# A change to a kernel

A Trainium2 kernel in raw Bass. Each change is traced through the code before it is run; then its result is given, and at the end why.

## The inputs

From the reference program:

~~~python
D_MODEL = 1024
BATCH = 1
SEQ = 256
DEPTH = 2
GRID_W = 64
CTX_LEN = 256
HEAD_DIM = 64
ATTN_SCALE = HEAD_DIM ** -0.5
BLOCK = 128
N_MIX_HEADS = D_MODEL // HEAD_DIM
A_HEADS = N_MIX_HEADS // 2
A_KV_HEADS = A_HEADS // 4
A_WINDOW = 128
B_HEADS = N_MIX_HEADS - A_HEADS
NA_KH_MAX = 8
NA_KW = 16
NA_QCOLS = 16
NA_KCOLS = 32
C_HEADS = D_MODEL // (2 * HEAD_DIM)
C_VDIM = 2 * HEAD_DIM
ROPE_THETA = 10000.0
ROPE_AXIS_DIM = HEAD_DIM // 2
FF_DIM = 256 * math.ceil(8 * D_MODEL / (3 * 256))
N_EXPERTS = 8
TOP_K = 2
EXPERT_FF = 7 * D_MODEL // 2
LN_EPS = 1e-5
N_EVEN = (DEPTH + 1) // 2
N_ODD = DEPTH // 2
DN_ALPHA = (2 * DEPTH) ** 0.25
DN_BETA = (8 * DEPTH) ** -0.25
MASK_VALUE = -1e30
A_Q = A_HEADS * HEAD_DIM
A_KV = A_KV_HEADS * HEAD_DIM
B_W = B_HEADS * HEAD_DIM
AB_SPLITS = [A_Q, A_Q + A_KV, A_Q + 2 * A_KV, A_Q + 2 * A_KV + B_W, A_Q + 2 * A_KV + 2 * B_W]
AB_IN = A_Q + 2 * A_KV + 3 * B_W
AB_OUT = A_Q + B_W
C_QK = C_HEADS * 2 * HEAD_DIM
~~~

The reference program's inputs, by name, type and shape:

~~~text
x: float32 [1, 256, 1024]
c: float32 [1, 1024]
ctx: float32 [1, 256, 1024]
c_ctx: float32 [1024]
w_mod: float32 [2, 1024, 6144]
b_mod: float32 [2, 6144]
ln_g: float32 [2, 2, 1024]
ln_b: float32 [2, 2, 1024]
w_in_ab: float32 [1, 1024, 2304]
w_out_ab: float32 [1, 1024, 1024]
sink_a: float32 [1, 8]
rpb_b: float32 [1, 8, 15, 31]
w_in_c: float32 [1, 1024, 3072]
w_out_c: float32 [1, 1024, 1024]
lam_c: float32 [1, 4, 64]
subln_c: float32 [1, 128]
w_ffn_up: float32 [1, 1024, 5632]
w_ffn_down: float32 [1, 2816, 1024]
w_router: float32 [1, 1024, 8]
w_exp_up: float32 [1, 8, 1024, 7168]
w_exp_down: float32 [1, 8, 3584, 1024]
~~~

## The kernel

This version passes the check below. Parts that the changes do not touch are left out, as marked.

~~~python
import math
from contextlib import ExitStack
import numpy as np
import concourse.bass as bass
from concourse import mybir
F32 = mybir.dt.float32
F32R = mybir.dt.float32r
U32 = mybir.dt.uint32
I32 = mybir.dt.int32
ALU = mybir.AluOpType
ACT = mybir.ActivationFunctionType
AX = mybir.AxisListType
P = 128
D = 1024
KT = D // P
# ... lines 16 to 19 left out
DEPTH = 2
HD = 64
GRID_W = 64
ROWS = SEQ // GRID_W
# ... lines 24 to 30 left out
FF = 2816
FT = FF // P
DU = 1 + (FT - 2) // 4
# ... lines 34 to 38 left out
SCALE = HD ** -0.5
MASK = -1e30 / SCALE
LAM_INIT = 0.8 - 0.6 * math.exp(-0.3)
CW = 2048
MOD_UNITS = 12
MQ = 4
MOD_PRE, MOD_ATT0, MOD_ATT = 2, 4, 4
SUMMED = (2, 3, 8, 9, 10, 11)
LANE = 32
RING = 4
MRING = 8
DR = 2 * ROWS - 1
# ... lines 51 to 58 stand in the diff
PARTS = SEQ // LANE
NC = NE * PARTS
# ... lines 61 to 67 left out
def shape_constants():
    cn = np.zeros((P, C_ALL), np.float32)
# ... lines 70 to 80 left out
    inv = np.float32(10000.0) ** (-np.arange(0, half, 2, dtype=np.float32) / np.float32(half))
    ar = (t // GRID_W).astype(np.float32)[:, None] * inv
    ac = (t % GRID_W).astype(np.float32)[:, None] * inv
    ang = np.concatenate([ar, ar, ac, ac], -1).astype(np.float32)
    ang = np.concatenate([ang, ang], -1).T
    cn[:, C_COS:C_COS + SEQ] = np.cos(ang)
# ... lines 87 to 94 stand in the diff
    cm[:, M_TRI:M_TRI + P] = np.triu(np.ones((P, P), np.float32), 1)
    cm[:, M_IOTA:M_I32] = np.arange(M_I32 - M_IOTA, dtype=np.float32)
    cm[:, M_I32:M_I32 + P] = np.arange(P) % LANE
    cm[:, M_ONE:M_ONE + P] = 1.0
    cm[:, M_SUM:M_SUM + LANE] = np.tile(np.eye(LANE, dtype=np.float32), (P // LANE, 1))
    c = np.arange(NC)
# ... lines 101 to 117 left out
def trunk(nc, x, ctx_in, vecs, consts, item_consts, w_mod, ln_g, ln_b, w_in_ab, w_out_ab, sink_a, rpb, w_in_c,
          w_out_c, lam_c, subln, w_up, w_down, w_router, w_eup, w_edown, out):
    ctx = ExitStack()
    with ctx:
        base = 16512
        def sb(name, shape, dt, off):
            return nc.alloc_sbuf_tensor_at(name, shape, dt, offset=base + off)
        def sem(name):
            return ctx.enter_context(nc.semaphore(name))
        K = 1024
# ... lines 128 to 134 left out
        CN = sb("CN", [P, C_ALL], F32, 112 * K)
# ... lines 136 to 138 left out
        VT = sb("VT", [P, 160], F32, o); o += 640
        ST = sb("ST", [P, KT, LANE], F32, o); o += 1024
        MODC = sb("MODC", [P, DEPTH, 48, 2], F32, o); o += 768
        SINK = sb("SINK", [P, A_HEADS], F32, o); o += 32
        LAMP = sb("LAMP", [P, 4 * HD], F32, o); o += 1024
        SUBC = sb("SUBC", [P, 1], F32, o); o += 32
        SM = sb("SM", [P, 384], F32, o); o += 1536
        IDX = sb("IDX", [P, 2, 8], U32, o); o += 64
        R0 = 125 * K
# ... lines 148 to 150 left out
        RAWF = sb("RAWF", [P, 2, CW], F32, R0 + 16 * K)
# ... lines 152 to 154 left out
        BIAS = sb("BIAS", [P, 2, B_HEADS, SEQ], F32, R0 + 42 * K)
        V1 = sb("V1", [P, BLK, D], F32, R0 + 32 * K)
        TQ = sb("TQ", [P, P], F32, R0 + 48 * K)
# ... lines 158 to 168 stand in the diff
        OSBX = sb("OSBX", [P, D], F32, R0 + 52 * K)
        VR = sb("VR", [112, P], F32, R0 + 62 * K)
        VRN = sb("VRN", [48, P], F32, R0 + 62 * K + 512)
        ZP = sb("ZP", [B_HEADS * DR, ZL + 1], F32, R0 + 64 * K)
        GT = sb("GT", [P, FT, TOK], F32, R0)
        GH = sb("GH", [P, 2, 4, TOK], F32R, R0 + 44 * K)
        GL = sb("GL", [P, 2, 4, TOK], F32R, 16 * K)
        T = sb("T", [P, 2, 512], F32, R0 + 60 * K)
# ... lines 177 to 247 left out
        BACKR = sb("BACKR", [P, NS, 2 * P], F32R, 112 * K + 512)
# ... lines 249 to 265 left out
        CM = sb("CM", [P, CM_ALL], F32, R0 + 60 * K)
# ... lines 267 to 281 left out
        ACC = [sb(f"ACC{i}", [P, 512], F32, at) for i, at in enumerate((108 * K, 110 * K, R0 + 82624, o))]
# ... lines 283 to 288 left out
        SU = lambda g: SM[:, 32 + (g % 2) * 4:36 + (g % 2) * 4]
# ... lines 290 to 294 left out
        SS = lambda q: SM[:, 256 + 16 * q:264 + 16 * q]
# ... lines 296 to 314 left out
        MODF = SM[:, 352:368].rearrange("p (g k) -> p g k", g=2)
        GW = SM[:, 224:240].rearrange("p (b e) -> p b e", b=2)
        SLOTW = lambda n: SM[:, 368 + n:369 + n]
        PS = ctx.enter_context(nc.psum_tensor("PS", [P, 8, 512], F32))
        fbias = nc.dram_tensor("bias_rows", [B_HEADS * DR, GRID_W, ZL], F32, kind="Internal").ap()
        ident = CN[:, C_ID:C_ID + P]
# ... lines 321 to 343 stand in the diff
            steps = {"in": {i: [4 * 2 + i - 1] for i in range(1, 9)},
                     "down": {1: [32], 2: [33], 3: [34, 35], 4: [36, 37], 5: [38, 39]},
# ... lines 346 to 364 left out
        units = [(nh, u, 2 if u == 0 else 4, 0 if u == 0 else 4 * u - 2) for nh in range(2) for u in range(DU)]
        for nh, u, nk, k0 in units:
            rows = w_down[0][k0 * P:(k0 + nk) * P, nh * 512:(nh + 1) * 512]
            chunks.append(("h" if u == 0 else "m", rows.rearrange("(k p) n -> p k n", p=P)))
        C_IN1 = len(chunks)
# ... lines 370 to 398 left out
        def raw(kind, c):
            if (kind, c) in early:
                return RAWF[:, c, :]
            return RAW[:, pos[kind, c] % RING, :]
# ... lines 403 to 420 left out
        s_modused = sem("mod_chunk_used")
# ... lines 422 to 425 left out
        s_khalf = sem("first_contraction_half_used")
        s_fold = sem("norm_rows_folded")
# ... lines 428 to 435 stand in the diff
        s_zero = sem("zero_tile_ready")
        s_zp = sem("bias_pad_zeroed")
# ... lines 438 to 470 left out
        s_yread = sem("sublayer_out_read")
# ... lines 472 to 478 left out
        s_mul = sem("ffn_product_done")
# ... lines 480 to 486 left out
        s_prod = sem("up_product_in_psum")
# ... lines 488 to 574 left out
        y_read = [0, 8, 16, 20]
# ... lines 576 to 610 left out
        PROD, QW = 7, CW // 2
        NPROD = PROD * (FT // 2 - 1)
# ... lines 613 to 759 left out
        def _(sp):
# ... lines 761 to 833 left out
            sp.dma_start(LNR3[:, 0, :], ln_g[1, 1].partition_broadcast(P)).then_inc(s_lnr3, 16)
            sp.dma_start(LNR3[:, 1, :], ln_b[1, 1].partition_broadcast(P)).then_inc(s_lnr3, 16)
            for n, (b, half) in enumerate(((2, 0), (2, 1), (3, 0), (3, 1))):
                cols = slice(half * 512, (half + 1) * 512)
                sp.wait_ge(s_fin, n + 1)
                sp.dma_start(out[0, (b - 2) * P:(b - 1) * P, cols], X[:, b, cols]).then_inc(s_out, 16)
            sp.wait_ge(s_out, 64)
        @block.gpsimd
        def _(gp):
            gp.memset(ZP[:, :], 0.0).then_inc(s_zp, 1)
            gp.memset(ZERO[:, :], 0.0).then_inc(s_zero, 1)
            gp.memset(ST[:, :, 2:LANE], 0.0).then_inc(s_stz, 1)
            gp.dma_start(SINK[:, :], sink_a[0].partition_broadcast(P)).then_inc(s_small, 16)
            gp.dma_start(LAMP[:, :], lam_c[0].rearrange("a b -> (a b)").partition_broadcast(P)).then_inc(s_small, 16)
            gp.dma_start(SUBC[:, :], subln[0].rearrange("(p o) -> p o", o=1)).then_inc(s_small, 16)
            gp.wait_ge(s_zp, 1)
            for h in range(B_HEADS):
                gp.dma_start(ZP[h * DR:(h + 1) * DR, GRID_W - NKW:GRID_W - NKW + DC],
# ... lines 852 to 857 stand in the diff
            fb = fbias.rearrange("(h r) c z -> r h (c z)", h=B_HEADS)
            for r in range(ROWS):
                for kr in range(ROWS):
                    src = fb[kr - r + ROWS - 1][:, GRID_W - 1:GRID_W - 1 + GRID_W * (ZL - 1)]
                    src = src.rearrange("h (c y) -> c h y", y=ZL - 1)[:, :, 0:GRID_W]
                    p0 = (r % 2) * GRID_W
# ... lines 864 to 869 stand in the diff
                    gp.wait_ge(s_ln, ln_before[p])
                gp.dma_start(LNR[:, 0, :], ln_g[p // 2, p % 2].partition_broadcast(P)).then_inc(s_lnr, 16)
                gp.dma_start(LNR[:, 1, :], ln_b[p // 2, p % 2].partition_broadcast(P)).then_inc(s_lnr, 16)
                if p == 2:
                    gp.dma_start(CM[:, :], item_consts).then_inc(s_cm, 16)
                    gp.memset(WR[:, :, :], 0.0).then_inc(s_wz, 1)
                    gp.wait_ge(s_wz, 1)
                    gp.dma_start(WR[:, :, 0:NE], w_router[0].rearrange("(k p) e -> p k e", p=P)).then_inc(s_wr, 16)
            gp.wait_ge(s_lnr, 96)
            gp.wait_ge(s_xh, ln_before[2] + 2)
            gp.wait_ge(s_hps, h_before[3] + 4)
            gp.tensor_tensor(X[:, 3, :], X[:, 3, :], LNR[:, 0, :], ALU.mult).then_inc(s_gpx, 1)
            gp.wait_ge(s_sel, 1)
            gp.wait_ge(*small_used(0, "u", LEAD - 1, 3, 0))
            for part in (0, 1, 3):
                gp.memset(ACC[part][:, :], 0.0).then_inc(s_ini, 1)
            gp.wait_ge(*small_used(0, "u", LEAD, 1, 0))
            gp.memset(ACC[2][:, :], 0.0).then_inc(s_ini, 1)
        @block.tensor
        def _(pe):
            mm = nc.tensor.matmul
            def mm3(ps, ah, al, bh, bl, start, stop):
                mm(ps, ah, bh, start=start, stop=False)
                mm(ps, ah, bl, start=False, stop=False)
                return mm(ps, al, bh, start=False, stop=stop)
            def spin(n, bank, lo=0, cols=512):
                for _ in range(n):
                    mm(PS[:, bank, lo:lo + cols], ident, CN[:, C_COS:C_COS + cols], start=True, stop=True)
            pe.wait_ge(s_const, 48)
# ... lines 899 to 905 stand in the diff
                last.then_inc(s_modcol, 1)
            def mod_chunk(m):
# ... lines 908 to 914 stand in the diff
                    for j in range(4):
# ... lines 916 to 932 stand in the diff
                    if dt >= 6:
# ... lines 934 to 938 left out
            def first_half(t, w, j, ks):
                for k in ks:
                    if t == 0:
                        pe.wait_ge(s_hr, k + 1)
                    cols = slice(j * P, (j + 1) * P)
                    mm3(PS[:, tile_bank(0, t), :], kview("s", WH[:, w, :])[:, k, cols], kview("s", WL[:, w, :])[:, k, cols],
                        HH[:, k, :], HL[:, k, :], k == 0, False)
            pe.wait_ge(s_silu, 2)
# ... lines 947 to 956 left out
            pe.wait_ge(s_modc, 1)
# ... lines 958 to 986 left out
            def h_halves():
                for n, b in enumerate(ln_blocks(0)):
# ... lines 989 to 994 left out
                    if j == 0:
                        pe.wait_ge(s_yread, 4 + 4 * turn)
# ... lines 997 to 999 left out
                    for dt in range(KT):
                        bank, at = half_place(1, turn, dt)
                        last = nc.tensor.transpose(PS[:, bank, at + j * P:at + (j + 1) * P],
                                                   X[:, b, dt * P:(dt + 1) * P], ident)
                        if j == 1:
                            last.then_inc(s_hps, 1)
# ... lines 1006 to 1012 stand in the diff
                    bank, at = half_place(2, 0, dt)
                    last = nc.tensor.transpose(PS[:, bank, at + n * P:at + (n + 1) * P],
# ... lines 1015 to 1017 left out
            def turn_context(part):
                pe.wait_ge(s_xh, ln_before[1] + BLK)
                if part == 0:
                    pe.wait_ge(s_yread, y_read[1] + 8)
                else:
                    pe.wait_ge(s_hf, h_before[2] + KT + 4)
                for dt in range(4 * part, 4 * part + 4):
                    bank, at = half_place(2, 1, dt)
# ... lines 1026 to 1029 left out
            def early_pair(ps, h, w, q, toks):
# ... lines 1031 to 1033 left out
                for j in range(2):
                    cols = slice(j * P, (j + 1) * P)
# ... lines 1036 to 1044 left out
            def gates(p):
                l, seg = p // 2, 2 if p % 2 == 0 else 5
# ... lines 1047 to 1055 left out
            def project(l):
# ... lines 1057 to 1080 left out
                for kind in plan:
# ... lines 1082 to 1096 left out
                    elif c == C_IN1:
# ... lines 1098 to 1100 left out
                    else:
                        toks = lat if (l == 1 and kind == "q") else every
                        for j in range(2):
# ... lines 1104 to 1115 stand in the diff
                        if t[0] + b - t0 >= PB:
                            pe.wait_ge(s_qdr, t[0] + b - PB + 1)
                    for kh in range(2):
                        w = split_ready(c)
                        for b in range(BLK):
# ... lines 1121 to 1124 left out
                                           kh == 0 and k == 0, kh == 1 and k == 3)
                            if kh == 1:
# ... lines 1127 to 1144 stand in the diff
                    nk = n_keys(0, b)
                    for j in units:
# ... lines 1147 to 1163 left out
                def weigh(i, b, g, pair):
# ... lines 1165 to 1168 left out
                    for kt in range(nk // P):
                        for h in range(2):
                            j = 2 * pair + h
                            last = mm(PS[h * HD:(h + 1) * HD, 4 + i % 2, pair * P:(pair + 1) * P],
# ... lines 1173 to 1175 left out
                for i in range(2):
                    scores(i, *gs[i], (0, 1))
# ... lines 1178 to 1185 stand in the diff
                        mod_columns(u)
                    if i == 0:
                        mod_chunk(MQ * MOD_ATT0 + 2)
# ... lines 1189 to 1194 left out
                    if i == NG0 - 2:
                        pe.wait_ge(s_modc, MOD_ATT0 + MOD_ATT)
# ... lines 1197 to 1204 left out
            def attention1():
                pe.wait_ge(s_qdr, NT0 + NT1)
                pe.wait_ge(s_rope, N_ROPE // 2)
                def scores(i):
                    gi, (b, g) = NG0 + i, groups[1][i]
                    for j in range(4):
                        if (i, j) == (0, 3):
                            pe.wait_ge(s_modc, MOD_UNITS)
# ... lines 1213 to 1287 left out
            def ffn():
# ... lines 1289 to 1306 left out
                def product(st, m):
# ... lines 1308 to 1315 left out
                    elif n >= 4:
                        pe.wait_ge(*((s_silg, 2) if n < 6 else (s_mul, 2)))
# ... lines 1318 to 1322 left out
                    for j in range(2):
                        cols = slice(j * P, (j + 1) * P)
# ... lines 1325 to 1327 left out
                    last.then_inc(s_prod, 1)
# ... lines 1329 to 1332 left out
                pe.wait_ge(s_mul, FT - 2)
                for i, (nh, u, nk, k0) in enumerate(units):
# ... lines 1335 to 1339 left out
                    if i == 0:
                        pe.wait_ge(s_comb, NPROD - 2)
                    for n, b in enumerate(ln_blocks(1)):
                        tk = slice(b * P, (b + 1) * P)
                        for k in range(nk):
                            last = mm3(PS[:, y_bank(1, nh, b), :], down_hi(i)[:, k, tk], down_lo(i)[:, k, tk],
                                       kview(kind, WH[:, w, :])[:, k, :], kview(kind, WL[:, w, :])[:, k, :],
# ... lines 1347 to 1355 stand in the diff
                        last.then_inc(s_dn, 1)
# ... lines 1357 to 1369 stand in the diff
                for k in (0, 4, 1, 5, 2, 6, 3, 7):
                    if k < 4:
# ... lines 1372 to 1374 left out
                    lane = k % 4 * LANE
                    last = mm(PS[lane:lane + LANE, 4, 0:SEQ], WR[:, k, :], expert_tokens(k),
# ... lines 1377 to 1385 left out
                tri, one = CM[:, M_TRI:M_TRI + P], CM[:, M_ONE:M_ONE + P]
# ... lines 1387 to 1396 left out
                mm(PS[:, 2, 8:16], one, MASKS[:, 0, :], start=False, stop=True).then_inc(s_rk, 1)
                spin(1, 4)
                pe.wait_ge(s_pr, 1)
                mm(PS[0:NC, 3, 16:24], one[0:NC, 0:NC], CMPR, start=True, stop=True).then_inc(s_nd, 1)
# ... lines 1401 to 1405 left out
                mm(PS[0:NC, 3, 24:25], tri[0:NC, 0:NC], PRESX, start=True, stop=True).then_inc(s_ix, 1)
# ... lines 1407 to 1731 left out
        def _(act):
            fn = nc.scalar.activation
            done = [0]
            def split(upto):
                for c in range(done[0], min(upto, C_MOE)):
# ... lines 1737 to 1739 left out
                    fn(WH[:, place(c), 0:width(c)], raw("weight", c)[:, 0:width(c)], ACT.Copy).then_inc(s_hi, 1)
                    done[0] = c + 1
            act.wait_ge(s_vtc, 1)
            for s in range(2):
                fn(ST[:, :, s], VT[:, 96 + 8 * s:104 + 8 * s], ACT.Silu).then_inc(s_silu, 1)
            def gate_out(p, s):
                for half in range(2):
                    act.wait_ge(s_gps, (0, 4, 8, 10)[p] + (2 * (1 - s if p == 0 else s) if p < 2 else 0) + half + 1)
                    dst = GATE3 if p == 3 else GATE[:, s, :]
                    fn(dst[:, half * 512:(half + 1) * 512], PS[:, gate_bank(p, s, half), :], ACT.Copy)\
# ... lines 1750 to 1759 stand in the diff
                for dt in dts:
                    act.wait_ge(s_hps, dt + 1)
                    fn(F[:, dt, :], PS[:, token_bank(dt), :], ACT.Copy).then_inc(s_xt, 1)
            def modulate_first(half):
                act.wait_ge(s_xt, 4 * half + 4)
                act.wait_ge(s_modc, half + 1)
                for dt in (4 * half + 2, 4 * half + 3):
                    for s, lo in ((1, 0), (0, CTX)):
                        last = fn(F[:, dt, lo:lo + 256], F[:, dt, lo:lo + 256], ACT.Identity,
                                  bias=MODC[:, 0, dt, s:s + 1], scale=MODC[:, 0, 8 + dt, s:s + 1])
                    last.then_inc(s_hf, 2)
            def first_hi(c, half, ready):
                cols = slice(half * CW // 2, (half + 1) * CW // 2)
                act.wait_ge(*landed("weight", c))
                fn(WH[:, place(c), cols], raw("weight", c)[:, cols], ACT.Copy).then_inc(ready, 1)
# ... lines 1775 to 1785 left out
            def h_phase(h):
                l, seg = h // 2, 3 * (h % 2)
                act.wait_ge(s_modc, 10)
                for dt in range(KT):
                    act.wait_ge(s_hps, h_before[h] + dt + 1)
                    for s, lo in ((1, 0), (0, CTX)):
                        if h == 3 and s == 1:
                            continue
                        last = fn(F[:, dt, lo:lo + 256], PS[:, dt % 4, lo:lo + 256], ACT.Identity,
                                  bias=MODC[:, l, seg * 8 + dt, s:s + 1],
                                  scale=MODC[:, l, (seg + 1) * 8 + dt, s:s + 1])
                    last.then_inc(s_hf, 1)
            def h_router():
                act.wait_ge(s_modf, 1)
                act.wait_ge(s_hps, h_before[3] + 3)
                for dt in range(4):
                    fn(expert_tokens(dt).rearrange("p (b q) -> p b q", b=2), PS[:, 0:2, dt * P:(dt + 1) * P],
                       ACT.Identity, bias=MODF[:, 0, dt:dt + 1], scale=MODF[:, 1, dt:dt + 1]).then_inc(s_hf, 1)
            def project(l):
                t = 0 if l == 0 else NT0
                for c, tiles in projection(l):
# ... lines 1807 to 1809 left out
                    for cols, dst in tiles:
                        act.wait_ge(s_qps, t + 1)
                        if isinstance(dst, str):
                            for kv in range(A_KV):
                                for half in range(2):
                                    last = fn(KTT[half * HD:(half + 1) * HD, kv, :],
                                              PS[kv * HD:(kv + 1) * HD, tile_bank(l, t), cols], ACT.Copy)
                            last.then_inc(s_qdr, 1)
# ... lines 1818 to 1829 stand in the diff
                gs = groups[0]
                def exps(gi, b, j):
# ... lines 1832 to 1834 left out
                    fn(probs0(gi)[:, j, 0:nk], probs0(gi)[:, j, 0:nk], ACT.Exp, bias=NM(gi)[:, j:j + 1],
                       accum_out=SU(gi)[:, j:j + 1]).then_inc(s_exp, 1)
# ... lines 1837 to 1840 left out
                def block_hi(i):
                    b, g = gs[i]
# ... lines 1843 to 1849 stand in the diff
                for j in range(4):
# ... lines 1851 to 1879 left out
            def attention1():
                def exps(i):
                    gi = NG0 + i
                    for j in range(4):
                        act.wait_ge(s_nm, NG0 + 4 * i + j + 1)
                        fn(S[:, gi % 2, j, :], PS[:, S1_BANKS[j], :], ACT.Exp, bias=NM(gi)[:, j:j + 1],
                           scale=-1.0, accum_out=SU(gi)[:, j:j + 1]).then_inc(s_exp, 1)
# ... lines 1887 to 2011 left out
            def first_silu(j):
                act.wait_ge(s_up, j + 1)
                fn(T[:, j, :], PS[:, j, :], ACT.Silu).then_inc(s_silg, 1)
# ... lines 2015 to 2023 left out
            for st in range(1, FT // 2):
# ... lines 2025 to 2027 left out
                act.wait_ge(s_prod, n + 1)
                act.wait_ge(s_mul, 2 * st)
# ... lines 2030 to 2033 left out
                fn(T[:, 0, :], T[:, 0, :], ACT.Silu).then_inc(s_silg, 1)
                quarter_hi(n + 6)
                if st == FT // 2 - 1:
                    act.wait_ge(s_prod, n + 4)
# ... lines 2038 to 2044 left out
                fn(T[:, 1, :], T[:, 1, :], ACT.Silu).then_inc(s_silg, 1)
            split(C_DN + 2)
            for i in range(len(units)):
# ... lines 2048 to 2060 stand in the diff
            h_router()
            act.wait_ge(s_lp, 1)
# ... lines 2063 to 2067 left out
            def gathered(i, half):
                act.wait_ge(s_gat, i * 2 + (half + 1))
                for dt in range(4 * half, 4 * half + 4):
                    at = dt % 4 * SMALLS
                    last = fn(FS[:, dt, :], PS[:, 2 + half, at:at + SMALLS], ACT.Identity,
                              bias=MODC[:, 1, 24 + dt, 0:1], scale=MODC[:, 1, 32 + dt, 0:1])
# ... lines 2074 to 2083 left out
            def out_hi(j, nh, i, end):
# ... lines 2085 to 2087 left out
                fn(YSH[:, j, :], PS[:, 4 + j, :], ACT.Identity, bias=SM[:, 373:374], scale=SLOTW(j)).then_inc(s_y, 1)
            def out_last_hi(j):
                act.wait_ge(s_yg, j + 1)
                fn(YSH[:, j, :], YG[:, j, :], ACT.Identity, bias=SM[:, 373:374], scale=SLOTW(j)).then_inc(s_yh, 1)
            for dt in range(KT):
                act.wait_ge(s_gfp, dt // 4 + 1)
                last = fn(FS[:, dt, 0:LANE], PS[:, dt // 4, dt % 4 * LANE:(dt % 4 + 1) * LANE], ACT.Identity,
                          bias=MODC[:, 1, 24 + dt, 0:1], scale=MODC[:, 1, 32 + dt, 0:1])
# ... lines 2096 to 2266 left out
        def _(dve):
# ... lines 2268 to 2272 left out
            def link(ins):
                ins.then_inc(chain_sem[0], 1)
                chain[0] += 1
                dve.wait_ge(chain_sem[0], term[0] + chain[0])
# ... lines 2277 to 2284 left out
            v.tensor_copy(VT[:, :], PS[:, 7, 0:160]).then_inc(s_vtc, 1)
            dve.wait_ge(s_vtc, 1)
            for l in range(DEPTH):
                for seg in (1, 4):
# ... lines 2289 to 2295 stand in the diff
                    cols = MODC[:, 0, 0:16, :].rearrange("p (h u j) s -> p h u j s", h=2, u=2)[:, :, u, :, :]
                    bias = VT[:, 0:16].rearrange("p (h u j) -> p h u j", h=2, u=2)[:, :, u, :]
                else:
                    l, seg = divmod(u, 6)
                    cols = MODC[:, l, seg * 8:seg * 8 + 8, :].rearrange("p (h j) s -> p h j s", h=2)
                    at = l * 48 + seg * 8
                    bias = VT[:, at:at + 8].rearrange("p (h j) -> p h j", h=2)
                v.tensor_tensor(cols, ps, bias.unsqueeze(3).to_broadcast([P, 2, 4, 2]), ALU.add).then_inc(s_modc, 1)
# ... lines 2304 to 2330 stand in the diff
                    if j < 2:
                        for s, lo in ((1, 0), (0, CTX)):
                            last = v.tensor_scalar(F[:, dt, lo:lo + 256], F[:, dt, lo:lo + 256], MODC[:, 0, 8 + dt, s:s + 1],
                                                   MODC[:, 0, dt, s:s + 1], ALU.mult, ALU.add)
# ... lines 2335 to 2340 left out
            def first_lo(c, half, hi, ready):
                cols = slice(half * CW // 2, (half + 1) * CW // 2)
# ... lines 2343 to 2346 left out
            dve.wait_ge(s_modc, 1)
# ... lines 2348 to 2356 left out
            dve.wait_ge(s_modc, 2)
# ... lines 2358 to 2411 left out
            def attention0():
# ... lines 2413 to 2477 left out
                for i, (b, g) in enumerate(gs):
# ... lines 2479 to 2485 left out
                    if more:
                        front(i + 1, *gs[i + 1], 1)
# ... lines 2488 to 2495 stand in the diff
                block_lo(NG0 - 1)
                dve.wait_ge(s_modc, MOD_ATT0 + MOD_ATT)
                fold(0, 3, 0)
                fold(1, 0, 1).then_inc(s_fold, 1)
            def attention1():
# ... lines 2501 to 2519 left out
                def back(i):
# ... lines 2521 to 2523 left out
                    v.tensor_tensor(osb1(i // 4)[:, g * 256:(g + 1) * 256].rearrange("p (h d) -> p h d", h=2),
                                    PS[:, 4 + i % 2, 0:256].rearrange("p (h d) -> p h d", h=2),
                                    r[:, :, 0:1].to_broadcast([P, 2, P]), ALU.mult).then_inc(s_osb, 1)
# ... lines 2527 to 2535 left out
                def block_lo(q):
                    b = 2 + q
                    for half in range(2):
                        dve.wait_ge(s_oth, NG0 + 2 * q + half + 1)
                        dst = slice(half * 4, half * 4 + 4)
                        v.scalar_tensor_tensor(HL[:, dst, b * P:(b + 1) * P],
# ... lines 2542 to 2548 stand in the diff
                for i in range(NG1):
                    if i + 2 < NG1:
# ... lines 2551 to 2568 left out
            def residual_block(p, nh, b, between=None):
# ... lines 2570 to 2572 left out
                if p == 1:
                    dve.wait_ge(s_dn, nh * (DU + 3) + DU + i)
# ... lines 2575 to 2582 left out
                v.scalar_tensor_tensor(X[:, b, half], X[:, b, half], ALPHA, tmp[:, :],
                                       ALU.mult, ALU.add).then_inc(s_yread, 1)
                dve.wait_ge(s_yread, y_read[p] + nh * len(bs) + i + 1)
# ... lines 2586 to 2646 left out
            def fold_router():
                g, b = (VT[:, 112 + 8 * (4 + r):120 + 8 * (4 + r)] for r in range(2))
                shift, scale = (MODC[:, 1, 8 * (3 + r):8 * (4 + r), 0] for r in range(2))
                link(v.tensor_tensor(MODF[:, 0, :], scale, b, ALU.mult))
                v.tensor_tensor(MODF[:, 0, :], MODF[:, 0, :], shift, ALU.add)
                v.tensor_tensor(MODF[:, 1, :], scale, g, ALU.mult).then_inc(s_modf, 1)
            def mixer(l):
                for i, (c, _) in enumerate(projection(l)):
# ... lines 2655 to 2659 left out
                    if l == 1 and 2 <= i < 2 + BLK:
                        spread(1, i - 2)
# ... lines 2662 to 2671 stand in the diff
                if l == 0:
                    attention0()
# ... lines 2674 to 2688 left out
            def product_lo(i):
                nh, u, nk, k0 = units[i]
                dve.wait_ge(s_gh, i + 1)
                if i == 1:
                    dve.wait_ge(s_prod, NPROD - 1)
# ... lines 2694 to 2802 left out
            stage_product(FT // 2 - 1)
            for i in range(len(units)):
                split(min(C_DN + i + 3, C_IN1 + 1))
                if i + 2 < len(units):
                    product_lo(i + 2)
                mod_products("down", i)
# ... lines 2809 to 2817 stand in the diff
            v.memset(SM[:, 245:246], 0.0).then_inc(s_y, 6)
            v.memset(SM[:, 246:247], 0.0).then_inc(s_sused, SPI)
# ... lines 2820 to 2831 left out
            v.tensor_copy(parts(MASKP), MASKS.unsqueeze(3).to_broadcast([P, 2, NE, PARTS])).then_inc(s_rm, 1)
            v.tensor_tensor(DIF, M8[:, :, 1], M8[:, :, 0], ALU.subtract).then_inc(s_gx, 1)
            dve.wait_ge(s_rk, 1)
            counts, rows = PS[0:NC, 3, 0:1], PS[0:NC, 3, 8:16]
# ... lines 2836 to 3111 left out
INPUTS = ["x", "ctx", "vecs", "consts", "item_consts", "w_mod", "ln_g", "ln_b", "w_in_ab", "w_out_ab", "sink_a", "rpb_b",
          "w_in_c", "w_out_c", "lam_c", "subln_c", "w_ffn_up", "w_ffn_down", "w_router", "w_exp_up", "w_exp_down"]
def in_chunks(w, axes):
# ... lines 3115 to 3124 stand in the diff
    given = {k: np.ascontiguousarray(v) for k, v in inputs.items()}
    given["vecs"] = np.concatenate([given["b_mod"].reshape(-1, P), given["c"].reshape(-1, P),
                                    given["c_ctx"].reshape(-1, P)]
                                   + [given[n][l, j].reshape(-1, P) for l, j in ((0, 0), (0, 1), (1, 0))
                                      for n in ("ln_g", "ln_b")], axis=0)
# ... lines 3130 to 3147 left out
~~~

## The check

Each version is built for the chip and then run in the instruction-level simulator with its race detector on. The run must end, and the outputs must be finite and agree with the reference within bounds. A version can fail by a data race, a semaphore race, a deadlock, NaN or inf, wrong values, a read of memory that it has not written, or a refusal by the build. The simulator fills memory that was never written with NaN and refuses most reads of bytes that still belong to an earlier tile. The race detector takes semaphore waits and drains, with what follows from them, as order. Queue order serves between TensorE's matmuls and transposes, except in the row-tile case below; on another engine it does not order a compute instruction's write after an earlier compute instruction's read, whatever the distance. It also counts as data races, when nothing orders them, two engines on one PSUM bank and 32-partition quadrant, reads included; two matmuls from different row tiles of one tiling mode into one bank and quadrant; and two Pool instructions in which different Q7 cores both read or both write the same 16 partitions, the cores being counted from each operand's start partition. A wait on an engine's compute instruction covers its earlier compute instructions. Most reads of SBUF or PSUM bytes last written under another tensor's name are refused, padding included.

## Change 1, to the kernel above

~~~diff
--- before.py
+++ after.py
@@ -51,8 +51,7 @@
 DC = 2 * NKW - 1
 ZL = 2 * GRID_W - 1
 C_ID, C_MA, C_MB, C_COS, C_SIN, C_IOTA = 0, 128, 640, 704, 960, 1216
-C_ONE, LANES_ONE = 1224, 64
-C_ALL = C_ONE + LANES_ONE
+C_ALL = 1224
 NS = 3
 BIG = 2 * P
 SMALLS = NS * LANE
@@ -87,8 +86,6 @@
     turned_sign = np.where(np.arange(P) // 16 % 2 == 0, -1.0, 1.0)[:, None].astype(np.float32)
     cn[:, C_SIN:C_SIN + SEQ] = np.sin(ang) * turned_sign
     cn[:, C_IOTA:C_IOTA + 8] = np.arange(8, dtype=np.float32)
-    for lane in range(2):
-        cn[:, C_ONE + lane * LANE + lane] = 1.0
     return cn
 def item_constants():
     cm = np.zeros((P, CM_ALL), np.float32)
@@ -158,11 +155,9 @@
         S = sb("S", [P, 2, 4, 512], F32, R0 + 58 * K)
         SX = sb("SX", [P, 4, 512], F32, 80 * K)
         SW = sb("SW", [P, 4, 512], F32, 96 * K)
-        MSUM0 = sb("MSUM0", [P, 2, D], F32, R0 + 66 * K)
-        MSUM1 = sb("MSUM1", [P, 2, D], F32, 32 * K)
-        MSUM2 = sb("MSUM2", [P, 2, D], F32, R0 + 60 * K)
-        ROWS0 = sb("ROWS0", [P, 2, 2, P], F32, R0 + 80 * K)
-        ROWS1 = sb("ROWS1", [P, 2, P], F32, R0 + 56 * K)
+        CROWS = sb("CROWS", [P, 2, D], F32, R0 + 66 * K)
+        CROW1 = sb("CROW1", [P, 1, D], F32, R0 + 60 * K)
+        WASTE = [sb(f"WASTE{t}", [P, D], F32, R0 + at * K) for t, at in enumerate((74, 58))]
         PT = sb("PT", [P, 2, 512], F32, R0 + 74 * K)
         PT0 = sb("PT0", [P, 4, 512], F32, R0 + 74 * K)
         OSB = sb("OSB", [P, D], F32, R0 + 78 * K)
@@ -321,23 +316,17 @@
         def mod_row(u):
             if u < MOD_PRE:
                 return ROWS_PRE[:, u, 0:256].rearrange("p (h q) -> p h q", h=2)
-            if u < MOD_ATT0:
-                return ROWS0[:, u % 2, :, :]
-            if u >= 10:
-                return ROWS1[:, :, :]
             return ROWS_AT[:, 4 + u % 2 * 2:6 + u % 2 * 2, TOK - P:TOK]
         def mod_place(u):
             if u < MOD_PRE:
                 return 6 + u, 0
-            return (4 if u in (8, 9) else 7), 0
+            return 7, 0
         def column_place(u):
             if u < MOD_PRE:
                 return 2 + u, 0
             return 6, 0
-        def mod_sum(u, lane):
-            if u < MOD_ATT0:
-                return MSUM0[:, lane, :]
-            return (MSUM1 if u < 10 else MSUM2)[:, u % 2, :]
+        def mod_rows_before(u):
+            return sum(n not in SUMMED for n in range(u))
         def mod_lanes(u):
             return range(2 if u < MOD_ATT0 else 1)
         def summed_at(part, step):
@@ -428,8 +417,8 @@
         s_vt = sem("vectors_transposed")
         s_vtc = sem("vectors_copied")
         s_silu = sem("silu_c_ready")
-        s_modsum = sem("mod_products_summed")
-        s_modred = sem("mod_sums_in_psum")
+        s_crow = sem("c_rows_landed")
+        s_csilu = sem("silu_c_rows_ready")
         s_modrow = sem("mod_row_copied")
         s_modcol = sem("mod_columns_in_psum")
         s_modc = sem("mod_columns_ready")
@@ -852,6 +841,8 @@
                              rpb[0, h, KH_MAX - ROWS:KH_MAX - ROWS + DR]).then_inc(s_zpl, 16)
             gp.wait_ge(s_zpl, 16 * B_HEADS)
             gp.wait_ge(s_modused, MQ * MOD_PRE)
+            gp.dma_start(CROWS[:, :, :].rearrange("p s d -> p (s d)"),
+                         vecs[96:112].rearrange("r q -> (r q)").partition_broadcast(P)).then_inc(s_crow, 16)
             rows = ZP[:, 0:ZL]
             gp.dma_start(fbias, rows.unsqueeze(1).to_broadcast([B_HEADS * DR, GRID_W, ZL])).then_inc(s_fb, 16)
             gp.wait_ge(s_fb, 16)
@@ -864,6 +855,10 @@
                     gp.dma_start(BIAS[p0:p0 + GRID_W, r // 2, :, kr * GRID_W:(kr + 1) * GRID_W], src)\
                         .then_inc(s_bl, 16)
             for p in range(3):
+                if p == 2:
+                    gp.wait_ge(s_mul, FT)
+                    gp.dma_start(CROW1[:, 0, :], vecs[96:104].rearrange("r q -> (r q)").partition_broadcast(P))\
+                        .then_inc(s_crow, 16)
                 if p % 2 == 0:
                     gp.wait_ge(s_otr, 16 if p == 0 else 20)
                 else:
@@ -899,7 +894,7 @@
             nc.tensor.transpose(PS[:, 7, 0:112], VR[:, :], CN[0:112, C_ID:C_ID + 112])
             nc.tensor.transpose(PS[:, 7, 112:160], VRN[:, :], CN[0:48, C_ID:C_ID + 48]).then_inc(s_vt, 1)
             def mod_columns(u):
-                pe.wait_ge(s_modrow, u + 1)
+                pe.wait_ge(s_modrow, mod_rows_before(u) + 1)
                 bank, at = column_place(u)
                 for h in range(2):
                     last = nc.tensor.transpose(PS[:, bank, at + h * P:at + (h + 1) * P], mod_row(u)[:, h, :], ident)
@@ -908,7 +903,9 @@
                 u, q = divmod(m, MQ)
                 bank, at = mod_place(u)
                 if q == 0 and u >= MOD_ATT0:
-                    pe.wait_ge(s_modrow, u)
+                    pe.wait_ge(s_modrow, mod_rows_before(u))
+                if m == MQ * MOD_ATT0:
+                    pe.wait_ge(s_modused, m)
                 pe.wait_ge(*landed("mod", m))
                 w = raw("mod", m).rearrange("p (k j n) -> p k j n", k=2, j=4)
                 for k in range(2):
@@ -916,17 +913,6 @@
                         last = mm(PS[j * LANE:(j + 1) * LANE, bank, at:at + 256], ST[:, 2 * q + k, :], w[:, k, j, :],
                                   start=(q == 0 and k == 0), stop=(q == MQ - 1 and k == 1))
                 last.then_inc(s_modused, 1)
-            def mod_reduce(u):
-                bank, at = mod_place(u)
-                pe.wait_ge(s_modsum, SUMMED.index(u) + 1)
-                pe.wait_ge(s_modrow, u)
-                for lane in mod_lanes(u):
-                    one = CN[:, C_ONE + lane * LANE:C_ONE + (lane + 1) * LANE]
-                    for j in range(4):
-                        last = mm(PS[j * LANE:(j + 1) * LANE, bank, at:at + 256], one,
-                                  mod_sum(u, lane)[:, j * 256:(j + 1) * 256],
-                                  start=lane == 0, stop=lane == len(mod_lanes(u)) - 1)
-                last.then_inc(s_modred, 1)
             def turn_tokens(dts):
                 for dt in dts:
                     pe.wait_ge(s_x[dt // 4], 64)
@@ -1006,7 +992,6 @@
             def turn_latents(n):
                 if n == 0:
                     pe.wait_ge(s_yread, y_read[1] + 4)
-                    pe.wait_ge(s_modrow, 10)
                     pe.wait_ge(s_modc, 10)
                 pe.wait_ge(s_xh, ln_before[1] + n + 1)
                 for dt in range(KT):
@@ -1104,12 +1089,6 @@
                             tile(toks.stop - toks.start, standing(w, plain(j * P), toks))
                     if c in (C_IN1 + 1, C_IN1 + 2):
                         turn_context(c - C_IN1 - 1)
-                    if c == 4:
-                        mod_reduce(2)
-                    if c == 6:
-                        mod_columns(2)
-                    if c == C_IN1 + 7:
-                        mod_reduce(10)
                     c += 1
                 for nh in range(1 if l == 0 else 2):
                     for b in range(BLK):
@@ -1127,18 +1106,10 @@
                                 last.then_inc(s_qps, 1)
                         if kh == 0:
                             last.then_inc(s_khalf, 1)
-                        if c == C_IN1 + 9:
-                            mod_columns(10)
-                        if c == C_IN1 + 10:
-                            mod_reduce(11)
-                        if c == C_IN1 + 11:
-                            pe.wait_ge(s_modc, 11)
-                            mod_columns(11)
                         c += 1
                     t[0] += BLK
             def attention0():
                 gs = groups[0]
-                mod_reduce(3)
                 pe.wait_ge(s_qdr, NT0)
                 pe.wait_ge(s_rope, N_ROPE0 // 2)
                 def scores(gi, b, g, units):
@@ -1178,8 +1149,6 @@
                     mod_chunk(MQ * MOD_ATT0 + i)
                     scores(i, *gs[i], (2, 3))
                 for i, (b, g) in enumerate(gs):
-                    if i == 0:
-                        mod_columns(MOD_ATT0 - 1)
                     if i % 4 == 1 and i < MQ * MOD_ATT - 2:
                         u = MOD_ATT0 + i // 4
                         pe.wait_ge(s_modc, u)
@@ -1347,9 +1316,6 @@
                                        u == 0 and k == 0, u == DU - 1 and k == nk - 1)
                         if u == DU - 1:
                             last.then_inc(s_dn, 1)
-                        if (i, n) == (2 * DU - 1, 0):
-                            pe.wait_ge(s_modc, 9)
-                            mod_columns(9)
                         if (nh, u) == (1, DU - 1) and n >= 2:
                             turn_latents(n - 2)
                     if u < DU - 1:
@@ -1357,13 +1323,6 @@
                     if i == 0:
                         pe.wait_ge(s_mul, FT)
                         gates(1)
-                    if i == DU + 2:
-                        pe.wait_ge(s_yread, y_read[1] + 3)
-                        mod_reduce(8)
-                    if i == DU + 3:
-                        mod_columns(8)
-                    if i == DU + 4:
-                        mod_reduce(9)
                     c += 1
             def router():
                 pe.wait_ge(s_wr, 16)
@@ -1750,10 +1709,7 @@
                         .then_inc(s_gate, 1)
             def mod_row_out(u):
                 bank, at = mod_place(u)
-                if u in SUMMED:
-                    act.wait_ge(s_modred, SUMMED.index(u) + 1)
-                else:
-                    act.wait_ge(s_modused, MQ * u + MQ)
+                act.wait_ge(s_modused, MQ * u + MQ)
                 fn(mod_row(u), PS[:, bank, at:at + 256].rearrange("p (h q) -> p h q", h=2), ACT.Copy)\
                     .then_inc(s_modrow, 1)
             def tokens_out(dts):
@@ -1818,12 +1774,9 @@
                         else:
                             fn(dst, PS[:, tile_bank(l, t), cols], ACT.Copy).then_inc(s_qdr, 1)
                         t += 1
-                    if c == 4:
-                        mod_row_out(2)
-                    if c == C_IN1 + 7:
-                        mod_row_out(10)
-                    if c == C_IN1 + 10:
-                        mod_row_out(11)
+                    if c == 0:
+                        act.wait_ge(s_crow, 16)
+                        fn(CROWS[:, :, :], CROWS[:, :, :], ACT.Silu).then_inc(s_csilu, 1)
                     if c == C_IN1:
                         modulate(2, 1, range(0, 4))
             def attention0():
@@ -1843,7 +1796,6 @@
                     act.wait_ge(s_ops, 2 * i + 2)
                     fn(HH[:, 2 * g:2 * g + 2, b * P:(b + 1) * P],
                        PS[:, 4 + i % 2, 0:256].rearrange("p (j q) -> p j q", j=2), ACT.Copy).then_inc(s_oth, 1)
-                mod_row_out(MOD_ATT0 - 1)
                 act.wait_ge(s_lam, 1)
                 fn(LT[:, 2:4], LT[:, 0:2], ACT.Exp).then_inc(s_lame, 1)
                 sinks(0, gs[0][1])
@@ -2048,13 +2000,11 @@
                 if i == 0:
                     gate_out(1, 0)
                     gate_out(1, 1)
+                    act.wait_ge(s_crow, 32)
+                    fn(CROW1[:, :, :], CROW1[:, :, :], ACT.Silu).then_inc(s_csilu, 1)
                 split(min(C_DN + i + 3, C_IN1 + 1))
                 if i + 2 < len(units):
                     product_hi(i + 2)
-                if i == DU + 3:
-                    mod_row_out(8)
-                if i == DU + 5:
-                    mod_row_out(9)
             root_table()
             norm_latents()
             mixer(1)
@@ -2289,7 +2239,7 @@
                     at = VT[:, l * 48 + seg * 8:l * 48 + seg * 8 + 8]
                     link(v.tensor_scalar(at, at, 1.0, None, ALU.add))
             def mod_columns(u):
-                dve.wait_ge(s_modcol, u + 1)
+                dve.wait_ge(s_modcol, mod_rows_before(u) + 1)
                 bank, at = column_place(u)
                 ps = PS[:, bank, at:at + 256].rearrange("p (h j q) -> p h j q", h=2, j=4)[:, :, :, 0:2]
                 if u < MOD_PRE:
@@ -2304,27 +2254,28 @@
             def mod_products(part, step):
                 for m in summed_at(part, step):
                     u, q = divmod(m, MQ)
-                    w = raw("mod", m).rearrange("p (k n) -> p k n", k=2)
+                    l, seg = divmod(u, 6)
+                    w = raw("mod", m).rearrange("p (t k) -> p t k", t=2)
+                    lanes = len(mod_lanes(u))
+                    rows = CROWS if lanes == 2 else CROW1
                     if q == 0:
-                        dve.wait_ge(s_silu, 2)
-                        if u < MOD_ATT0:
-                            dve.wait_ge(s_modred, SUMMED.index(u))
-                        elif u < 10:
-                            dve.wait_ge(s_prod, NPROD)
+                        dve.wait_ge(s_csilu, 1 if lanes == 2 else 2)
+                    if m == MQ * (MOD_ATT0 + MOD_ATT):
+                        dve.wait_ge(s_prod, NPROD)
+                    dve.wait_ge(s_modused, m)
                     dve.wait_ge(*landed("mod", m))
-                    for k in range(2):
-                        for lane in mod_lanes(u):
-                            acc, s = mod_sum(u, lane), ST[:, 2 * q + k, lane:lane + 1]
-                            if (q, k) == (0, 0):
-                                last = v.tensor_scalar(acc, w[:, k, :], s, None, ALU.mult)
-                            else:
-                                last = v.scalar_tensor_tensor(acc, w[:, k, :], s, acc, ALU.mult, ALU.add)
-                            if (k, lane) != (1, mod_lanes(u)[-1]):
-                                link(last)
+                    for t in range(2):
+                        for lane in range(lanes):
+                            last = v.tensor_tensor_reduce(out=w[:, t, :] if lane == lanes - 1 else WASTE[t][:, :], in0=w[:, t, :],
+                                                          in1=rows[:, lane, :], scale=1.0, scalar=0.0, op0=ALU.mult,
+                                                          op1=ALU.add,
+                                                          accum_out=MODC[:, l, 8 * seg + 2 * q + t, lane:lane + 1])
                     last.then_inc(s_modused, 1)
-                    dve.wait_ge(s_modused, m + 1)
                     if q == MQ - 1:
-                        v.memset(SM[:, 220:221], 0.0).then_inc(s_modsum, 1)
+                        dve.wait_ge(s_modused, m + 1)
+                        cols = MODC[:, l, 8 * seg:8 * seg + 8, 0:lanes]
+                        bias = VT[:, 48 * l + 8 * seg:48 * l + 8 * seg + 8].unsqueeze(2).to_broadcast([P, 8, lanes])
+                        v.tensor_tensor(cols, cols, bias, ALU.add).then_inc(s_modc, 1)
             def first_split(half, js=range(4)):
                 for j in js:
                     dt = 4 * half + j
@@ -2488,8 +2439,6 @@
                         front_top(i + 1, *gs[i + 1])
                     normalise(i, 2)
                     normalise(i, 3)
-                    if i == 0:
-                        mod_columns(MOD_ATT0 - 1)
                     if i % 4 == 1 and i < MQ * MOD_ATT - 2:
                         mod_columns(MOD_ATT0 + i // 4)
                 block_lo(NG0 - 2)
@@ -2542,7 +2491,6 @@
                                                PS[:, turn1_bank(q, half), :].rearrange("p (j q) -> p j q", j=4),
                                                SUBC[:, :], HH[:, dst, b * P:(b + 1) * P].bitcast(F32),
                                                ALU.mult, ALU.subtract).then_inc(s_otr, 1)
-                mod_columns(11)
                 front(0)
                 front(1)
                 combine(0)
@@ -2662,10 +2610,7 @@
                     mod_products("in1" if l else "in", i)
                     if l == 0 and i == 5:
                         mask_biases()
-                    if l == 0 and i == 7:
-                        mod_columns(2)
                     if l == 1 and i == 10:
-                        mod_columns(10)
                         dve.wait_ge(s_modc, 11)
                         fold_router()
                 dve.wait_ge(s_rope, (N_ROPE0 if l == 0 else N_ROPE) // 2)
@@ -2809,9 +2754,6 @@
                 if i == DU:
                     dve.wait_ge(s_ln, 4)
                     residual(1, 0)
-                if i == DU + 5:
-                    mod_columns(8)
-                    mod_columns(9)
             norm_latents()
             mixer(1)
             v.memset(SM[:, 244:245], 0.0).then_inc(s_blo, BPI)
@@ -3115,10 +3057,15 @@
     w = w.transpose(axes)
     return np.ascontiguousarray(w).reshape(*w.shape[:-2], CW)
 def mod_chunks(w):
-    w = w.reshape(DEPTH, MQ, 2, P, 6, 2, 4, P)
-    first = w[0, :, :, :, 0:2].swapaxes(3, 4)
-    units = np.concatenate([first, w[0, :, :, :, 2:6], w[1]], axis=3)
-    return np.ascontiguousarray(units.transpose(3, 0, 2, 1, 5, 4, 6)).reshape(MOD_UNITS, MQ, P, CW)
+    by_rows = w.reshape(DEPTH, MQ, 2, P, 6, 2, 4, P)
+    first = by_rows[0, :, :, :, 0:2].swapaxes(3, 4)
+    units = np.concatenate([first, by_rows[0, :, :, :, 2:6], by_rows[1]], axis=3)
+    units = np.ascontiguousarray(units.transpose(3, 0, 2, 1, 5, 4, 6)).reshape(MOD_UNITS, MQ, P, CW)
+    for u in SUMMED:
+        l, seg = divmod(u, 6)
+        by_columns = w.reshape(DEPTH, D, 6, D)[l, :, seg, :].T.reshape(MQ, 2, P, D)
+        units[u] = by_columns.swapaxes(1, 2).reshape(MQ, P, CW)
+    return units
 def kernel(**inputs):
     import concourse.bacc as bacc
     from concourse.bass_utils import run_bass_kernel_spmd
~~~

### Trace

1. The diff in order.
 - Constants: C_ONE and the lane selectors go; C_ALL is 1224.
 - Buffers: MSUM0/1/2 and ROWS0/1 become CROWS (R0+66K, 8 KiB), CROW1 (R0+60K, 4 KiB) and WASTE (R0+74K and R0+58K, 4 KiB each).
 - Helpers: mod_row and mod_place lose the summed units; mod_rows_before is added.
 - Semaphores: s_modsum and s_modred become s_crow and s_csilu.
 - Pool: one broadcast DMA into CROWS, one into CROW1.
 - TensorE: s_modrow counts are renumbered, m = 16 waits for s_modused, mod_reduce and its calls go, and turn_latents drops a wait.
 - ScalarE: mod_row_out for summed units goes; two in-place Silu instructions are added.
 - VectorE: mod_products becomes `tensor_tensor_reduce` with accumulators into MODC, plus a bias add; mod_columns calls for summed units go.
 - Host: mod_chunks lays the summed units out by output column.

2. Selector removal. `one = CN[:, C_ONE...` was in mod_reduce, which is gone. CN shrinks at its tail, and every printed remaining index ends at or before 1224. Closed.

3. Host layout against device indices. `.T.reshape(MQ, 2, P, D)` makes output column q·256 + t·128 + p the row (q, t, p). After swapaxes, partition p holds t = 0 and t = 1, each of 1024 inputs, matching `"p (t k) -> p t k"`. For u = 2, q = 0, t = 1 the accumulator goes to MODC[:, 0, 17, lane], which is segment 2, column 1. For u = 11, q = 3, t = 1 it goes to MODC[:, 1, 47, 0]. The bias VT[:, 48l+8seg...] has the same order, and the existing scale-segment adjustment adds 1 to it. CROWS row 0 is vecs 96..103 (c) and row 1 is 104..111 (c_ctx), as in ST's lanes. Values agree.

4. Row counters. SUMMED is (2, 3, 8, 9, 10, 11). mod_rows_before gives 0, 1 for u = 0, 1, then 2 for u = 4, 3 for u = 5 and 5 for u = 7. Only six units now increment s_modrow and s_modcol. Unit 4 waits for s_modrow 2 before its chunks and 3 before its transpose; unit 7 waits for 6. Each has one producer. Consistent.

5. s_modused has two producers. Can their increments race? TensorE supplies 1..8; VectorE waits for 8 before m = 8 and supplies 9..16; TensorE waits for 16 before m = 16 and supplies 17..32; VectorE waits for 32 before m = 32. Each handover is a wait, so no value can be reached by mixed increments. "in" steps 1..8 carry m = 8..15, before attention0, so TensorE is not blocked for ever.

6. s_crow and s_csilu. The Pool queue issues CROWS after s_modused 8; ScalarE waits for 16 after projection chunk 0 and raises s_csilu to 1. For CROW1, Pool waits for s_mul FT and ScalarE waits for 32 after gate_out(1). VectorE needs s_csilu 2 at m = 32, in "down" step 1. gates(1) follows s_mul FT on TensorE, and none of these waits for unit 8. No cycle appears.

7. CROW1 against its neighbours. T occupies R0+60K..64K; its FFN product use ends by s_mul FT, which Pool waits for. CM later overwrites R0+60K, but after s_otr 20, which comes from VectorE's attention1 after the products in program order. S in attention1 is written after s_nm, likewise later. Whether residual's `tmp` lies there is in lines left out.

8. CROWS sits where MSUM0 sat but is filled earlier, after s_modused 8. ZP ends at R0+64.5K and BIAS at R0+58K. The printed tensors that overlap it, such as S, belong to attention. The places of ROWS_PRE and the mod ring are left out.

9. The new inner loop, for m = 8 (u = 2, lanes = 2). Four instructions issue:
 - t=0, lane 0: in0 w[:,0,:], in1 CROWS row 0, out WASTE[0], accumulator MODC[:,0,16,0].
 - t=0, lane 1: in0 w[:,0,:], in1 CROWS row 1, out **w[:,0,:]**, accumulator MODC[:,0,16,1].
 - t=1, lane 0: in0 w[:,1,:], out WASTE[1].
 - t=1, lane 1: in0 w[:,1,:], out w[:,1,:].

 All operands are SBUF F32 starting at partition 0, legal for VectorE by the Trainium skill's access rules for SBUF.

10. Is lane 1's write to w[:, 0, :] ordered after lane 0's read of it? In the old loop every step except a chunk's last was wrapped in `link(last)`, which increments a chain semaphore and makes VectorE wait for it. The new loop has no link. The waits (on s_csilu at q = 0, `dve.wait_ge(s_modused, m)` and landed) all stand before the first of the four, and `last.then_inc(s_modused, 1)` after the fourth. Between lane 0 and lane 1 stands nothing. The check says that on engines other than TensorE queue order does not order a write after an earlier read, whatever the distance. So lane 0's read of the 4 KiB and lane 1's write of it are unordered. The Trainium skill's VectorE page also says its DRAIN is not a data-visibility fence and does not make same-engine dependencies safe.

11. Does the in-place write within one instruction matter? Lane 1 reads and writes the same elements at the same positions, so there is no partial overlap. The pair of separate instructions is the issue, and it recurs for t = 1 and for every m from 8 to 15.

12. Remaining accesses. WASTE[t] is rewritten once per chunk, and the next chunk's wait on s_modused m covers the previous write. For u = 8..11 lanes = 1, so each half of w has one instruction, in place, with no prior reader on VectorE. The bias add waits for s_modused m + 1 before reading MODC. The DMA refill of the slot follows s_modused, which covers all four instructions.

13. Weighing. Counts, layout and waits across engines hold. The one certain fault is the read of w by lane 0 and its overwrite by lane 1 in units 2 and 3, issued back to back with no wait, on every schedule. Numbers would probably be right, but the race detector should report it at m = 8, in the first projection, before any output exists. The forecast is a data race.

Verdict before the run: it fails with a data race (chance of passing: 9 in 100).

### Result

The version passed the check. It also gave the right result on a Trainium2 chip.

## Why change 1 passed

A near version failed with a data race:

~~~text
RaceCondition: Single-core race (core 0)
WRITE(WASTE_80) without proper synchronization with prior op WRITE(WASTE_80) which is DVE instruction #44, but this WRITE is only synchronized with DVE instructions through #42.
Prior Instruction I-16049 : DVE TENSOR_TENSOR_REDUCE wait:S[raw_landed1]>=48 out=[dt.float32@WASTE_80_set:[[1024, 128], [1, 1024]], dt.float32@MODC_60_set+32:[[192, 128], [1, 1]]] in=[dt.float32@RAW_53_set+2048:[[8192, 128], [1, 1024]], dt.float32@CROWS_78_set:[[2048, 128], [1, 1024]], 0, 1] isa_opcode=174 verify=True op_name=TENSOR_TENSOR_REDUCE rd1_en=True subdim=0 shape=CustomDveShape.TTSS imm2=0.0 row=1 perf_max=0 stateful=False 
[cut]
~~~

From that version to this one:

~~~diff
--- before.py
+++ after.py
@@ -158,5 +158,5 @@
         CROWS = sb("CROWS", [P, 2, D], F32, R0 + 66 * K)
         CROW1 = sb("CROW1", [P, 1, D], F32, R0 + 60 * K)
-        WASTE = sb("WASTE", [P, D], F32, R0 + 74 * K)
+        WASTE = [sb(f"WASTE{t}", [P, D], F32, R0 + at * K) for t, at in enumerate((74, 58))]
         PT = sb("PT", [P, 2, 512], F32, R0 + 74 * K)
         PT0 = sb("PT0", [P, 4, 512], F32, R0 + 74 * K)
@@ -2263,8 +2263,9 @@
                     if m == MQ * (MOD_ATT0 + MOD_ATT):
                         dve.wait_ge(s_prod, NPROD)
+                    dve.wait_ge(s_modused, m)
                     dve.wait_ge(*landed("mod", m))
                     for t in range(2):
                         for lane in range(lanes):
-                            last = v.tensor_tensor_reduce(out=WASTE[:, :] if lanes == 2 else w[:, t, :], in0=w[:, t, :],
+                            last = v.tensor_tensor_reduce(out=w[:, t, :] if lane == lanes - 1 else WASTE[t][:, :], in0=w[:, t, :],
                                                           in1=rows[:, lane, :], scale=1.0, scalar=0.0, op0=ALU.mult,
                                                           op1=ALU.add,
~~~

The easiest place to break is the scratch output of the unlinked reductions for units 2 and 3, which have two lanes. The near version sent all four to one `WASTE`. Its message names the earlier write: instruction #44 reads `CROWS` row 0 and accumulates at `MODC` + 32, that is segment 2, column 0, lane 0, so m = 8, t = 0, lane 0. The later writer is not named; likely it is lane 1 of t = 0. It was ordered only through #42. The message fits the check's rule: two writes of the same bytes on the Vector queue need a wait or an explicit drain between them.

Now `out=w[:, t, :] if lane == lanes - 1 else WASTE[t][:, :]` gives the four reductions of a chunk four different outputs. Across chunks `dve.wait_ge(s_modused, m)` covers the previous use of each `WASTE[t]`.

Lane 1 still overwrites the `w` half that lane 0 read, with no wait between. The run accepts this. Likely it is because lane 1 reads those same bytes itself. The detector's own reason is not printed. The chip run gave the right result.

The trace in hindsight. The forecast went wrong in step 13, which called step 10's finding "the one certain fault". Step 10 took lane 1's `out=w[:, t, :]` as an unordered write after lane 0's read. The check's sentence about a write after an earlier read, taken literally, supports that, and no printed wait contradicts it. What was assumed is that an instruction reading the very bytes it overwrites is treated like a blind overwrite. The code shows `in0=w[:, t, :]` in the same instruction; step 11 saw this and dismissed it. The warning cited from the VectorE page concerns a read after a write, not this direction, so it did not support the finding.

Step 12 correctly closed the reuse of `WASTE[t]` by the wait for m. Step 1 lists `WASTE[1]` at R0+58K, but no step noted that it runs to R0+62K, over the first half of `CROW1` at R0+60K. `gp.wait_ge(s_mul, FT)` before that DMA separates the two: the two-lane units end in the first projection.

To carry over. When VectorE reductions are unlinked, check every discarded output for two writes to the same bytes with no wait between, and judge an in-place output separately, since that instruction also reads those bytes.
